# A change to a kernel

A Trainium2 kernel in Tile for eight cores. Each change is traced through the code before it is run; then its result is given, and at the end why.

## The inputs

From the reference program:

~~~python
D_MODEL = 2048
BATCH = 1
SEQ = 512
DEPTH = 1
CONV_GROUPS = 8
CONV_WIDTH = D_MODEL // 2
CONV_K = 3
SGU_GROUPS = 8
SGU_WIDTH = D_MODEL // 2
SGU_GROUP_DIM = SGU_WIDTH // SGU_GROUPS
CHUNK = 128
N_BRANCH = 2
BRANCH_WIDTH = CONV_WIDTH
D_IN = 3 * CONV_WIDTH + 2 * SGU_WIDTH + N_BRANCH * D_MODEL
N_EXPERT_GROUPS = 4
EXPERTS_PER_GROUP = 8
N_EXPERTS = N_EXPERT_GROUPS * EXPERTS_PER_GROUP
TOP_K = 2
D_EXPERT = D_MODEL // 4
MOE_BLOCK = 128
EPS = 1e-6
kernel_name = "hybrid_conv_sgu_hmoe_block"
_drawn_inputs = setup_float32
def setup_float32(seed: int = 0) -> dict:
    key = jax.random.key(0)
    ks = jax.random.split(key, 24)
    def nrm(k, shape, scale):
        return jax.random.normal(k, shape, jnp.float32) * scale
    d = D_MODEL
    return {
        "x": nrm(ks[0], (BATCH, SEQ, d), 1.0),
        "norm1_g": 1.0 + nrm(ks[1], (DEPTH, d), 0.02),
        "w_in": nrm(ks[2], (DEPTH, d, D_IN), d ** -0.5),
        "b_gate": nrm(ks[3], (DEPTH, N_BRANCH * d), 0.02),
        "conv_w": nrm(ks[4], (DEPTH, CONV_K, CONV_WIDTH), CONV_K ** -0.5),
        "ln_v_g": 1.0 + nrm(ks[5], (DEPTH, SGU_WIDTH), 0.02),
        "ln_v_b": nrm(ks[6], (DEPTH, SGU_WIDTH), 0.02),
        "sgu_w": nrm(ks[7], (DEPTH, SGU_GROUPS, CHUNK, CHUNK), CHUNK ** -0.5),
        "sgu_b": 1.0 + nrm(ks[8], (DEPTH, SGU_GROUPS, CHUNK), 0.02),
        "w_branch": nrm(ks[9], (DEPTH, N_BRANCH, BRANCH_WIDTH, d), BRANCH_WIDTH ** -0.5),
        "w_out": nrm(ks[10], (DEPTH, d, d), d ** -0.5),
        "norm2_g": 1.0 + nrm(ks[11], (DEPTH, d), 0.02),
        "router_g": nrm(ks[12], (DEPTH, d, N_EXPERT_GROUPS), d ** -0.5),
        "router_g_b": nrm(ks[13], (DEPTH, N_EXPERT_GROUPS), 0.01),
        "router_e": nrm(ks[14], (DEPTH, d, N_EXPERTS), d ** -0.5),
        "router_e_b": nrm(ks[15], (DEPTH, N_EXPERTS), 0.01),
        "w_gate": nrm(ks[16], (DEPTH, N_EXPERTS, d, D_EXPERT), d ** -0.5),
        "w_up": nrm(ks[17], (DEPTH, N_EXPERTS, d, D_EXPERT), d ** -0.5),
        "w_down": nrm(ks[18], (DEPTH, N_EXPERTS, D_EXPERT, d), D_EXPERT ** -0.5),
        "final_g": 1.0 + nrm(ks[19], (d,), 0.02),
    }
def setup_float32(seed=0):
    import zlib
    import numpy as np
    out = dict(_drawn_inputs(seed))
    spreads = {}
    factors = {'b_gate': 3.573,
     'ln_v_g': 18.981,
     'ln_v_b': 21.524,
     'sgu_b': 14.431,
     'router_g_b': 17.749,
     'router_e_b': 22.021,
     'final_g': 8.479,
     'norm2_g': 4.738}
    for name, (base, spread) in spreads.items():
        noise = np.random.default_rng([zlib.crc32(name.encode()), seed]).standard_normal(out[name].shape)
        drawn = base * np.exp(spread * noise) if base else spread * noise
        out[name] = __import__('jax').numpy.asarray(drawn.astype(out[name].dtype))
    for name, factor in factors.items():
        out[name] = (out[name] * factor).astype(out[name].dtype)
    return out
def setup_inputs():
    return {k: jnp.asarray(v).astype(jnp.bfloat16) for k, v in setup_float32(0).items()}
~~~

## The kernel

This version passes the check below. Lines that stand in the diff are not repeated here, as marked.

~~~python
import concourse.bass as bass
from concourse import mybir
from concourse.masks import make_identity
F32 = mybir.dt.float32
BF = mybir.dt.bfloat16
F16 = mybir.dt.float16
I32 = mybir.dt.int32
U32 = mybir.dt.uint32
AF = mybir.ActivationFunctionType
OP = mybir.AluOpType
AX = mybir.AxisListType
G = [list(range(8))]
KB = 1024
EPS = 1e-6
SC = 2.0 ** -6
ALL = ("core_a", "core_b", "hbm")
def input_shard_spec():
    return {
        "w_gate": (None, ALL, None, None),
        "w_up": (None, ALL, None, None),
        "w_down": (None, ALL, None, None),
        "w_branch": (None, None, None, ALL),
        "w_out": (None, None, ALL),
        "sgu_w": (None, ALL, None, None),
        "sgu_b": (None, ALL, None),
        "ln_v_g": (None, ALL),
        "ln_v_b": (None, ALL),
        "conv_w": (None, None, ALL),
    }
def kernel(tc, ins, outs):
    nc = tc.nc
    pid = nc.partition_id()
    V, S, T, P = nc.vector, nc.scalar, nc.tensor, nc.gpsimd
    ybuf = nc.dram_tensor("ybuf", [4, 8, 4, 128, 256], BF)
    loads = []
    def load(out, in_, depth=3, eng=None):
        d = (eng or nc.sync).dma_start(out=out, in_=in_)
        if depth and len(loads) >= depth:
            tc.add_manual_dep(
                d.ins, loads[-depth].ins.name,
                mybir.DependencyInfo(mybir.DependencyClass.Sync, mybir.DependencyReason.DATA),
                reason="bound the loads in flight")
        if depth:
            loads.append(d)
        return d
    win = ins["w_in"].rearrange("o (k p) n -> p (o k) n", p=128)
# ... lines 47 to 55 stand in the diff
            return cst.tile(shape, dt, name=name)
        st_all = ct("st_all", [128, 8, 24], F32)
        lg_all = ct("lg_all", [128, 8, 148], F32)
        id32 = ct("id32", [128, 128], F32)
        id16 = ct("id16", [128, 128], F16)
        rows = ct("rows", [40, 128], BF)
        cols = ct("cols", [128, 40], F32)
        lng = ct("lng", [128, 128], BF)
        lnb = ct("lnb", [128, 128], BF)
        g2bc = ct("g2bc", [128, 256], BF)
        fgbc = ct("fgbc", [128, 256], BF)
        rbias = ct("rbias", [128, 36], BF)
        rt = ct("rt", [128, 2, 36], BF)
        xmine = ct("xmine", [128, 4, 256], BF)
        wst = ct("wst", [128, 128], BF)
        wsT = ct("wsT", [128, 128], BF)
        sgb = ct("sgb", [1, 128], BF)
        ones_r = ct("ones_r", [1, 128], F16)
        ones_b = ct("ones_b", [128, 128], BF)
        tri = ct("tri", [128, 128], BF)
        iota128 = ct("iota128", [128, 128], F32)
        iota32 = ct("iota32", [128, 32], F32)
        dsc = ct("dsc", [128, 4], F32)
# ... lines 79 to 118 stand in the diff
        V.memset(ones_b[:], 1.0)
        P.affine_select(out=tri[:], in_=ones_b[:], pattern=[[1, 128]], compare_op=OP.is_gt, fill=0.0, base=0, channel_multiplier=-1)
        P.iota(iota128[:], pattern=[[1, 128]], base=0, channel_multiplier=0, allow_small_or_imprecise_dtypes=True)
        P.iota(iota32[:], pattern=[[1, 32]], base=0, channel_multiplier=0, allow_small_or_imprecise_dtypes=True)
        P.iota(dsc[:], pattern=[[-1, 4]], base=4, channel_multiplier=0, allow_small_or_imprecise_dtypes=True)
        nhalf = ct("nhalf", [128, 4], F32)
# ... lines 125 to 131 stand in the diff
                def mt(name, shape, dt, bufs=1):
# ... lines 133 to 172 stand in the diff
                vt = mt("vt", [128, 4, 128], F32)
                V.tensor_copy(out=vt[:].rearrange("p a b -> p (a b)"), in_=pvt[:])
                st = mt("st", [128, 4, 6], F32)
                for t in range(4):
                    V.bn_stats(out=st[:, t, :], in_=vt[:, t, :])
# ... lines 178 to 186 stand in the diff
                V.tensor_tensor(out=xc[:, 2:514], in0=pxa[:], in1=cpre[:], op=OP.mult)
                pb = proj(wins["b"])
                cv = bt("cv", [128, 512], F32, 150 * KB)
# ... lines 190 to 198 stand in the diff
                V.tensor_scalar(mv[:, :, 1], mv[:, :, 1], EPS, None, op0=OP.add)
                P.tensor_tensor(out=mv[:, :, 1], in0=mv[:, :, 1], in1=nhalf[:], op=OP.pow)
                for t in range(4):
# ... lines 202 to 261 stand in the diff
            a = bt("wg%d" % e, [128, 16, 512], BF, o)
            b = bt("wu%d" % e, [128, 16, 512], BF, o + 16 * KB)
# ... lines 264 to 274 stand in the diff
        with tc.collective(replica_groups=G, shared_outs=[ybuf[:], fin[:], ssf[:]], sems=6) as cc, \
                tc.sbuf_pool(name="moe", bufs=1) as mo:
            def mt(name, shape, dt, bufs=1):
                return mo.tile(shape, dt, name=name, tag=name, bufs=bufs)
            with tc.psum_pool(name="psR", bufs=1) as pr:
                lg = mt("lg", [128, 148], F32)
                V.tensor_reduce(out=lg[:], in_=lg_all[:].rearrange("p r f -> p f r"), axis=AX.X, op=OP.add)
                rstd = mt("rstd", [128, 4], F32)
                V.tensor_scalar(rstd[:], lg[:, 144:148], 1.0 / 2048, EPS * SC * SC, op0=OP.mult, op1=OP.add)
                P.tensor_tensor(out=rstd[:], in0=rstd[:], in1=nhalf[:], op=OP.pow)
                L = mt("L", [128, 4, 36], F32)
                V.tensor_tensor(out=L[:], in0=lg[:, 0:144].rearrange("p (t n) -> p t n", n=36), in1=rstd[:].unsqueeze(2).broadcast_to([128, 4, 36]), op=OP.mult)
                V.tensor_tensor(out=L[:], in0=L[:], in1=rbias[:].unsqueeze(1).broadcast_to([128, 4, 36]), op=OP.add)
                def first_max(src, n, dscore, name):
                    mxv = mt(name + "m", [128, 4], F32)
                    V.tensor_reduce(out=mxv[:], in_=src, axis=AX.X, op=OP.max)
                    oh = mt(name + "o", [128, 4, n], F32)
                    V.tensor_tensor(out=oh[:], in0=src, in1=mxv[:].unsqueeze(2).broadcast_to([128, 4, n]), op=OP.is_equal)
                    V.tensor_tensor(out=oh[:], in0=oh[:], in1=dscore.unsqueeze(1).broadcast_to([128, 4, n]), op=OP.mult)
                    m2 = mt(name + "n", [128, 4], F32)
                    V.tensor_reduce(out=m2[:], in_=oh[:], axis=AX.X, op=OP.max)
                    V.tensor_tensor(out=oh[:], in0=oh[:], in1=m2[:].unsqueeze(2).broadcast_to([128, 4, n]), op=OP.is_equal)
                    return mxv, oh
                gm, goh = first_max(L[:, :, 0:4], 4, dsc[:], "g")
                ex = mt("ex", [128, 4, 4], F32)
                V.tensor_tensor(out=ex[:], in0=L[:, :, 0:4], in1=gm[:].unsqueeze(2).broadcast_to([128, 4, 4]), op=OP.subtract)
                S.activation(out=ex[:], in_=ex[:], func=AF.Exp)
                gwt = mt("gwt", [128, 4], F32)
                V.tensor_reduce(out=gwt[:], in_=ex[:], axis=AX.X, op=OP.add)
                V.reciprocal(out=gwt[:], in_=gwt[:])
                el4 = mt("el4", [128, 4, 4, 8], F32)
                V.tensor_tensor(out=el4[:], in0=L[:, :, 4:36].rearrange("p t (g j) -> p t g j", j=8), in1=goh[:].unsqueeze(3).broadcast_to([128, 4, 4, 8]), op=OP.mult)
                es = mt("es", [128, 4, 8], F32)
                V.tensor_reduce(out=es[:], in_=el4[:].rearrange("p t g j -> p t j g"), axis=AX.X, op=OP.add)
                m1, o1 = first_max(es[:], 8, dsc8[:], "a")
                V.scalar_tensor_tensor(es[:], o1[:], -1e30, es[:], op0=OP.mult, op1=OP.add)
                m2, o2 = first_max(es[:], 8, dsc8[:], "b")
                w1 = mt("w1", [128, 4], F32)
                w2 = mt("w2", [128, 4], F32)
                V.tensor_tensor(out=w2[:], in0=m2[:], in1=m1[:], op=OP.subtract)
                S.activation(out=w2[:], in_=w2[:], func=AF.Exp)
                V.tensor_scalar(w1[:], w2[:], 1.0, None, op0=OP.add)
                V.reciprocal(out=w1[:], in_=w1[:])
                V.scalar_tensor_tensor(w1[:], w1[:], SC, gwt[:], op0=OP.mult, op1=OP.mult)
                V.tensor_tensor(out=w2[:], in0=w2[:], in1=w1[:], op=OP.mult)
                M1 = mt("M1", [128, 4, 4, 8], F32)
                M2 = mt("M2", [128, 4, 4, 8], F32)
                M = mt("M", [128, 4, 32], BF)
                for Mi, oi in ((M1, o1), (M2, o2)):
                    V.tensor_tensor(out=Mi[:], in0=goh[:].unsqueeze(3).broadcast_to([128, 4, 4, 8]), in1=oi[:].unsqueeze(2).broadcast_to([128, 4, 4, 8]), op=OP.mult)
                V.tensor_tensor(out=M[:], in0=M1[:].rearrange("p t g j -> p t (g j)"), in1=M2[:].rearrange("p t g j -> p t (g j)"), op=OP.add)
                pk = pr.tile([128, 5, 32], F32, name="pk")
                for t in range(5):
                    if t < 4:
                        T.matmul(pk[:, t, :], lhsT=tri[:], rhs=M[:, t, :], start=True, stop=(t == 0))
                    for u in range(t):
                        T.matmul(pk[:, t, :], lhsT=ones_b[:], rhs=M[:, u, :], start=(t == 4 and u == 0), stop=(u == t - 1))
                rk = mt("rk", [128, 5, 32], F32)
                V.tensor_copy(out=rk[:], in_=pk[:])
                cnt = mt("cnt", [1, 4], F32)
                cnti = mt("cnti", [1, 4], I32)
                V.tensor_scalar(cnt[:], rk[0:1, 4, bass.ds(pid * 4, 4)], 1.0, 128.0, op0=OP.max, op1=OP.min)
                V.tensor_copy(out=cnti[:], in_=cnt[:])
                r1 = mt("r1", [128, 4, 4], F32)
                V.tensor_scalar(r1[:], rk[:, 0:4, bass.ds(pid * 4, 4)], 1.0, None, op0=OP.add)
                V.tensor_tensor(out=r1[:], in0=r1[:], in1=M[:, :, bass.ds(pid * 4, 4)], op=OP.mult)
                V.tensor_scalar(r1[:], r1[:], -1.0, None, op0=OP.add)
                sel = mt("sel", [128, 4, 4, 128], BF)
                for e in range(4):
                    for t in range(4):
                        V.tensor_scalar(sel[:, e, t, :], iota128[:], r1[:, t, e:e + 1], rstd[:, t:t + 1], op0=OP.is_equal, op1=OP.mult)
                rowi = mt("rowi", [128, 4, 2], U32)
                for j, Mi in enumerate((M1, M2)):
                    Mv = Mi[:].rearrange("p t g j -> p t (g j)")
                    tm = mt("tm", [128, 4, 32], F32)
                    ro = mt("ro", [128, 4], F32)
                    hi = mt("hi", [128, 4], F32)
                    h2 = mt("h2", [128, 4], F32)
                    V.tensor_tensor(out=tm[:], in0=Mv, in1=rk[:, 0:4, :], op=OP.mult)
                    V.tensor_reduce(out=ro[:], in_=tm[:], axis=AX.X, op=OP.add)
                    V.tensor_scalar(hi[:], ro[:], 128.0, 3968.0, op0=OP.is_ge, op1=OP.mult)
                    for lim in (256.0, 384.0):
                        V.tensor_scalar(h2[:], ro[:], lim, 3968.0, op0=OP.is_ge, op1=OP.mult)
                        V.tensor_tensor(out=hi[:], in0=hi[:], in1=h2[:], op=OP.add)
                    V.tensor_tensor(out=ro[:], in0=ro[:], in1=hi[:], op=OP.add)
                    V.tensor_tensor(out=tm[:], in0=Mv, in1=iota32[:].unsqueeze(1).broadcast_to([128, 4, 32]), op=OP.mult)
                    V.tensor_reduce(out=hi[:], in_=tm[:], axis=AX.X, op=OP.add)
                    V.scalar_tensor_tensor(rowi[:, :, j], hi[:], 128.0, ro[:], op0=OP.mult, op1=OP.add)
            with tc.psum_pool(name="psB", bufs=1) as pb:
# ... lines 364 to 371 stand in the diff
                    rn = T.value_load(cnti[0:1, e:e + 1], min_val=1, max_val=128)
                    sr = T.shape_register(e)
                    T.move_shape([sr], [[(1, rn)]])
                    srs.append(sr)
                def select(e):
                    sr = srs[e]
                    for q in range(4):
                        for k4 in range(4):
                            k = q * 4 + k4
                            for t in range(4):
                                T.matmul(psel[q][:, k4, :].shape_from_register(sr), lhsT=hTok[:, k // 2, t, (k % 2) * 128:(k % 2 + 1) * 128],
                                         rhs=sel[:, e, t, :].shape_from_register(sr), start=(t == 0), stop=(t == 3))
                        (V.tensor_copy if q % 2 else S.copy)(out=xsel[:, e, q * 4:(q + 1) * 4, :], in_=psel[q][:])
                def expert(e):
                    sr = srs[e]
                    for w, p in ((wg, pgu[0]), (wu, pgu[1])):
                        for j in range(4):
                            for k in range(16):
                                T.matmul(p[:, j, :].shape_from_register(sr), lhsT=w[e][:, k, j * 128:(j + 1) * 128],
                                         rhs=xsel[:, e, k, :].shape_from_register(sr), start=(k == 0), stop=(k == 15))
                    sg = mt("sg", [128, 4, 128], F32)
                    hT = mt("hT", [128, 4, 128], BF, 2)
                    S.activation(out=sg[:], in_=pgu[0][:], func=AF.Silu)
                    V.tensor_tensor(out=hT[:], in0=pgu[1][:], in1=sg[:], op=OP.mult)
                    ye = bt("ye%d" % e, [128, 4, 512], BF, (160 + 4 * (e % 2)) * KB)
                    for n in range(4):
                        p = pdn[n % 2]
                        for j in range(4):
                            T.matmul(p[:], lhsT=hT[:, j, :], rhs=wd[e][:, j, n * 512:(n + 1) * 512], start=(j == 0), stop=(j == 3))
                        (V.tensor_copy if n % 2 else S.copy)(out=ye[:, n, :], in_=p[:])
                    cc.remote_dma_broadcast_einops(ybuf[0, :, e], ye[:].rearrange("p a (b c) -> p (a b) c", c=256), remote_sem=cc.sems[e], rearrange="R p S c -> S R p c")
                    cc.wait_inc(cc.sems[e], 16, acquire=[ybuf[0, :, e]])
                for e in range(4):
                    select(e)
                for e in range(4):
                    expert(e)
                fout = bt("fout", [128, 4, 256], BF, 168 * KB)
                pss = mt("pss", [128, 4], F32)
                jk = mt("jk", [128, 256], BF)
                yrows = ybuf[:].rearrange("a b c p f -> (a b c p) f")
                gt = [[bt("gt%d%d" % (t, j), [128, 256], BF, 170 * KB + 512 * (2 * t + j)) for j in range(2)] for t in range(4)]
                for t in range(4):
                    for j, w in enumerate((w1, w2)):
                        P.indirect_dma_start(out=gt[t][j][:], out_offset=None, in_=yrows,
                                             in_offset=bass.IndirectOffsetOnAxis(ap=rowi[:, t, j:j + 1], axis=0))
                        V.scalar_tensor_tensor(h[:, t, :], gt[t][j][:], w[:, t:t + 1], h[:, t, :], op0=OP.mult, op1=OP.add)
                    S.activation(out=jk[:], in_=h[:, t, :], func=AF.Square, accum_out=pss[:, t:t + 1])
                    V.tensor_tensor(out=fout[:, t, :], in0=h[:, t, :], in1=fgbc[:], op=OP.mult)
                cc.remote_dma_broadcast_einops(ssf[:], pss[:], remote_sem=cc.sems[4], repeat="R p f -> S p R f")
                cc.wait_inc(cc.sems[4], 16, acquire=[ssf[:]])
                cc.remote_dma_broadcast_einops(fin[:], fout[:].rearrange("p t c -> p (t c)"), remote_sem=cc.sems[5], repeat="R p f -> S p R f")
                cc.wait_inc(cc.sems[5], 16, acquire=[fin[:]])
                rs = mt("rs", [128, 4], F32)
                V.tensor_reduce(out=rs[:], in_=ssf[:].rearrange("p r t -> p t r"), axis=AX.X, op=OP.add)
                V.tensor_scalar(rs[:], rs[:], 1.0 / 2048, EPS * SC * SC, op0=OP.mult, op1=OP.add)
                P.tensor_tensor(out=rs[:], in0=rs[:], in1=nhalf[:], op=OP.pow)
                o = bt("o", [128, 4, 8, 256], BF, 64 * KB)
                orr = outs[0].rearrange("o (t p) d -> p (o t) d", p=128)
                fv = fin[:].rearrange("p r (t c) -> p t r c", c=256)
                for t in range(4):
                    if t % 2:
                        S.activation(out=o[:, t], in_=fv[:, t], func=AF.Copy, scale=rs[:, t:t + 1])
                    else:
                        V.tensor_scalar(o[:, t], fv[:, t], rs[:, t:t + 1], None, op0=OP.mult)
                    nc.sync.dma_start(out=orr[:, t, :], in_=o[:, t].rearrange("p r c -> p (r c)"))
~~~

## The check

Each version is built for the chip and then run in the instruction-level simulator with its race detector on. The run must end, and the outputs must be finite and agree with the reference within bounds. A version can fail by a data race, a semaphore race, a deadlock, NaN or inf, wrong values, a read of memory that it has not written, or a refusal by the build. The simulator fills memory that was never written with NaN and refuses most reads of bytes that still belong to an earlier tile. Tile gives a tile its slot at its first write; tiles of one tag take their slots in the order in which the code first writes them, while other ready work may be reordered; a deadlock over slots is found when the kernel is built. The race detector takes semaphore waits and drains, with what follows from them, as order. Queue order serves between TensorE's matmuls and transposes, except in the row-tile case below; on another engine it does not order a compute instruction's write after an earlier compute instruction's read, whatever the distance. It also counts as data races, when nothing orders them, two engines on one PSUM bank and 32-partition quadrant, reads included; two matmuls from different row tiles of one tiling mode into one bank and quadrant; and two Pool instructions in which different Q7 cores both read or both write the same 16 partitions, the cores being counted from each operand's start partition. A wait on an engine's compute instruction covers its earlier compute instructions. Most reads of SBUF or PSUM bytes last written under another tensor's name are refused, padding included.

## Change 1, to the kernel above

~~~diff
--- before.py
+++ after.py
@@ -47,9 +47,9 @@
     with tc.sbuf_pool(name="big", bufs=1) as big, tc.sbuf_pool(name="cst", bufs=1) as cst:
         def bt(name, shape, dt, off):
             return big.tile(shape, dt, name=name, offset=off)
-        x_tok = bt("x_tok", [128, 4, 2048], BF, 48 * KB)
-        junk = bt("junk", [128, 2048], BF, 64 * KB)
-        y_all = bt("y_all", [128, 8, 2, 512], F16, 96 * KB)
+        x_tok = bt("x_tok", [128, 4, 2048], BF, 0)
+        y_all = bt("y_all", [128, 8, 2, 512], F16, 48 * KB)
+        xnT = bt("xnT", [128, 16, 512], F16, 96 * KB)
         m_all = bt("m_all", [128, 8, 2, 512], F16, 112 * KB)
         hTok = bt("hTok", [128, 8, 4, 256], BF, 160 * KB)
         def ct(name, shape, dt):
@@ -79,40 +79,40 @@
         h = ct("h", [128, 4, 256], F32)
         prt = ct("prt", [128, 148], F32)
         xr = ins["x"].rearrange("o (t p) d -> p (o t) d", p=128)
-        for t in range(4):
-            load(x_tok[:, t, :], xr[:, t, :], depth=0)
         A = nc.scalar
         V.memset(rows[:], 0.0)
         A.dma_start(out=rows[0:16, :], in_=ins["norm1_g"].rearrange("o (k p) -> (o k) p", p=128))
+        offs = {"v": 4096, "u": 3072, "c": 0, "a": 2048, "b": 1024}
+        wins = {n: bt("win_%s" % n, [128, 16, 128], BF, (16 + 4 * i) * KB) for i, n in enumerate("vucab")}
+        for c in range(4):
+            load(x_tok[:, :, c * 512:(c + 1) * 512], xr[:, :, c * 512:(c + 1) * 512], depth=0)
+            load(wins["v"][:, c * 4:(c + 1) * 4, :], win[:, c * 4:(c + 1) * 4, bass.ds(pid * 128 + 4096, 128)], depth=0)
+        for n in "ucab":
+            load(wins[n][:], win[:, :, bass.ds(pid * 128 + offs[n], 128)])
         for r in range(2):
             A.dma_start(out=rows[32 + 2 * r:34 + 2 * r, :],
                         in_=ins["b_gate"][0:1, bass.ds(pid * 256 + 2048 * r, 256)].rearrange("o (k p) -> (o k) p", p=128))
         A.dma_start(out=rows[36:39, :], in_=ins["conv_w"].rearrange("o k p -> (o k) p"))
-        A.dma_start(out=wst[:], in_=ins["sgu_w"].rearrange("o g t s -> t (o g s)"))
-        A.dma_start(out=sgb[:], in_=ins["sgu_b"].rearrange("o g t -> o (g t)"))
-        A.dma_start(out=lng[:], in_=ins["ln_v_g"].broadcast_to([128, 128]))
-        A.dma_start(out=lnb[:], in_=ins["ln_v_b"].broadcast_to([128, 128]))
-        wins = {}
-        offs = {"v": 4096, "u": 3072, "c": 0, "a": 2048, "b": 1024}
-        for i, n in enumerate("vucab"):
-            wins[n] = bt("win_%s" % n, [128, 16, 128], BF, (80 + 4 * i if i < 4 else 128) * KB)
-            load(wins[n][:], win[:, :, bass.ds(pid * 128 + offs[n], 128)])
+        P.dma_start(out=wst[:], in_=ins["sgu_w"].rearrange("o g t s -> t (o g s)"))
+        P.dma_start(out=sgb[:], in_=ins["sgu_b"].rearrange("o g t -> o (g t)"))
+        P.dma_start(out=lng[:], in_=ins["ln_v_g"].broadcast_to([128, 128]))
+        P.dma_start(out=lnb[:], in_=ins["ln_v_b"].broadcast_to([128, 128]))
         gw = []
         for r in range(2):
-            w = bt("wing%d" % r, [128, 16, 256], BF, (132 + 8 * r) * KB)
+            w = bt("wing%d" % r, [128, 16, 256], BF, (64 + 8 * r) * KB)
             load(w[:], win[:, :, bass.ds(pid * 256 + 5120 + 2048 * r, 256)])
             gw.append(w)
         w_br = bt("w_br", [128, 16, 256], BF, 80 * KB)
         load(w_br[:], ins["w_branch"].rearrange("o r (k p) n -> p (o r k) n", p=128))
-        w_out = bt("w_out", [128, 16, 256], BF, 152 * KB)
+        w_out = bt("w_out", [128, 16, 256], BF, 128 * KB)
         load(w_out[:], ins["w_out"].rearrange("o (k p) n -> p (o k) n", p=128))
-        A.dma_start(out=xmine[:], in_=xr[:, :, bass.ds(pid * 256, 256)])
-        A.dma_start(out=g2bc[:], in_=ins["norm2_g"][0:1, bass.ds(pid * 256, 256)].broadcast_to([128, 256]))
-        A.dma_start(out=fgbc[:], in_=ins["final_g"].rearrange("(o d) -> o d", o=1)[0:1, bass.ds(pid * 256, 256)].broadcast_to([128, 256]))
-        A.dma_start(out=rbias[:, 0:4], in_=ins["router_g_b"][0:1, :].broadcast_to([128, 4]))
-        A.dma_start(out=rbias[:, 4:36], in_=ins["router_e_b"][0:1, :].broadcast_to([128, 32]))
-        A.dma_start(out=rt[:, :, 0:4], in_=ins["router_g"][0, bass.ds(pid * 256, 256), :].rearrange("(k p) n -> p k n", p=128))
-        A.dma_start(out=rt[:, :, 4:36], in_=ins["router_e"][0, bass.ds(pid * 256, 256), :].rearrange("(k p) n -> p k n", p=128))
+        P.dma_start(out=xmine[:], in_=xr[:, :, bass.ds(pid * 256, 256)])
+        P.dma_start(out=g2bc[:], in_=ins["norm2_g"][0:1, bass.ds(pid * 256, 256)].broadcast_to([128, 256]))
+        P.dma_start(out=fgbc[:], in_=ins["final_g"].rearrange("(o d) -> o d", o=1)[0:1, bass.ds(pid * 256, 256)].broadcast_to([128, 256]))
+        P.dma_start(out=rbias[:, 0:4], in_=ins["router_g_b"][0:1, :].broadcast_to([128, 4]))
+        P.dma_start(out=rbias[:, 4:36], in_=ins["router_e_b"][0:1, :].broadcast_to([128, 32]))
+        P.dma_start(out=rt[:, :, 0:4], in_=ins["router_g"][0, bass.ds(pid * 256, 256), :].rearrange("(k p) n -> p k n", p=128))
+        P.dma_start(out=rt[:, :, 4:36], in_=ins["router_e"][0, bass.ds(pid * 256, 256), :].rearrange("(k p) n -> p k n", p=128))
         make_identity(nc, id32[:])
         V.tensor_copy(out=id16[:], in_=id32[:])
         V.memset(ones_r[:], 1.0)
@@ -125,7 +125,7 @@
         V.memset(nhalf[:], -0.5)
         dsc8 = ct("dsc8", [128, 8], F32)
         P.iota(dsc8[:], pattern=[[-1, 8]], base=8, channel_multiplier=0, allow_small_or_imprecise_dtypes=True)
-        with tc.collective(replica_groups=G, shared_outs=[st_all[:], y_all[:], m_all[:], lg_all[:], hTok[:]], sems=6) as cc:
+        with tc.collective(replica_groups=G, shared_outs=[st_all[:], y_all[:], m_all[:], lg_all[:], hTok[:]], sems=10) as cc:
             with tc.sbuf_pool(name="mix", bufs=1) as mx, tc.psum_pool(name="psA", bufs=1) as pa:
                 def ps(shape=[128, 512], dt=F32, tag="ps", bufs=6):
                     return pa.tile(shape, dt, name=tag, tag=tag, bufs=bufs)
@@ -133,40 +133,66 @@
                     return mx.tile(shape, dt, name=name, tag=name, bufs=bufs)
                 idb = mt("idb", [128, 128], BF)
                 V.tensor_copy(out=idb[:], in_=id32[:])
-                pt = ps([128, 512], BF, "pst", 2)
-                T.transpose(pt[:, 0:40], rows[:], idb[0:40, 0:40])
-                V.tensor_copy(out=cols[:], in_=pt[:, 0:40])
+                def small_cols(r0, r1):
+                    pt = ps([128, 512], BF, "pst", 2)
+                    T.transpose(pt[:, 0:r1 - r0], rows[r0:r1, :], idb[r0:r1, r0:r1])
+                    V.tensor_copy(out=cols[:, r0:r1], in_=pt[:, 0:r1 - r0])
+                small_cols(0, 16)
+                junk = bt("junk", [128, 512], BF, 144 * KB)
+                ssc = mt("ssc", [128, 4, 4], F32)
+                ss = mt("ss", [128, 4], F32)
+                pv = ps()
+                for c in range(4):
+                    for k in range(4 * c, 4 * c + 4):
+                        p = ps([128, 512], BF, "pst", 2)
+                        for t in range(4):
+                            T.transpose(p[:, t * 128:(t + 1) * 128], x_tok[:, t, k * 128:(k + 1) * 128], idb[:])
+                        if k % 4 == 3:
+                            S.activation(out=xnT[:, k, :], in_=p[:], func=AF.Copy, scale=cols[:, k:k + 1])
+                        else:
+                            V.tensor_scalar(xnT[:, k, :], p[:], cols[:, k:k + 1], None, op0=OP.mult)
+                        T.matmul(pv[:], lhsT=wins["v"][:, k, :], rhs=xnT[:, k, :], start=(k == 0), stop=(k == 15))
+                    for t in range(4):
+                        S.activation(out=junk[:], in_=x_tok[:, t, c * 512:(c + 1) * 512], func=AF.Square, accum_out=ssc[:, t, c:c + 1])
+                V.tensor_reduce(out=ss[:], in_=ssc[:], axis=AX.X, op=OP.add)
+                V.tensor_scalar(ss[:], ss[:], 1.0 / 2048, EPS, op0=OP.mult, op1=OP.add)
+                P.tensor_tensor(out=ss[:], in0=ss[:], in1=nhalf[:], op=OP.pow)
+                diag = bt("diag", [128, 4, 128], F32, 144 * KB)
+                ones32 = bt("ones32", [128, 128], F32, 146 * KB)
+                V.memset(ones32[:], 1.0)
+                for t in range(4):
+                    V.tensor_scalar(diag[:, t, :], id32[:], ss[:, t:t + 1], None, op0=OP.mult)
+                prb = ps()
+                T.matmul(prb[:], lhsT=ones32[:], rhs=diag[:].rearrange("p a b -> p (a b)"), start=True, stop=True)
+                rbc = mt("rbc", [128, 512], F32)
+                rbc2 = bt("rbc2", [128, 512], F32, 148 * KB)
+                V.tensor_copy(out=rbc[:], in_=prb[:])
+                V.tensor_tensor(out=rbc2[:], in0=rbc[:], in1=rbc[:], op=OP.mult)
+                small_cols(32, 39)
                 pt = ps([128, 512], BF, "pst", 2)
                 T.transpose(pt[:, 0:128], wst[:], idb[:])
                 V.tensor_copy(out=wst[:], in_=pt[:, 0:128])
                 P.affine_select(out=wsT[:], in_=wst[:], pattern=[[1, 128]], compare_op=OP.is_ge, fill=0.0, base=0, channel_multiplier=-1)
-                ss = mt("ss", [128, 4], F32)
-                diag = bt("diag", [128, 4, 128], F16, 148 * KB)
-                for t in range(4):
-                    S.activation(out=junk[:], in_=x_tok[:, t, :], func=AF.Square, accum_out=ss[:, t:t + 1])
-                    V.tensor_scalar(ss[:, t:t + 1], ss[:, t:t + 1], 1.0 / 2048, EPS, op0=OP.mult, op1=OP.add)
-                    P.tensor_tensor(out=ss[:, t:t + 1], in0=ss[:, t:t + 1], in1=nhalf[:, 0:1], op=OP.pow)
-                    V.tensor_scalar(diag[:, t, :], id32[:], ss[:, t:t + 1], None, op0=OP.mult)
-                xnT = bt("xnT", [128, 16, 512], F16, 64 * KB)
-                for k in range(16):
-                    p = ps()
-                    for t in range(4):
-                        T.matmul(p[:, t * 128:(t + 1) * 128], lhsT=x_tok[:, t, k * 128:(k + 1) * 128], rhs=diag[:, t, :], start=True, stop=True)
-                    if k % 2:
-                        V.tensor_scalar(xnT[:, k, :], p[:], cols[:, k:k + 1], None, op0=OP.mult)
-                    else:
-                        S.activation(out=xnT[:, k, :], in_=p[:], func=AF.Copy, scale=cols[:, k:k + 1])
                 def proj(w, c0=0):
                     p = ps()
                     for k in range(16):
                         T.matmul(p[:], lhsT=w[:, k, c0:c0 + 128], rhs=xnT[:, k, :], start=(k == 0), stop=(k == 15))
                     return p
-                pv = proj(wins["v"])
-                gv = mt("f0", [128, 512], F32)
-                S.activation(out=gv[:], in_=pv[:], func=AF.Gelu_apprx_tanh)
+                gs = {}
+                def gate(d, r):
+                    pg = proj(gw[r], d * 128)
+                    g = bt("g%d%d" % (d, r), [128, 512], F16, (88 + 2 * d + r) * KB)
+                    tg = mt("tg", [128, 512], F32, 2)
+                    V.tensor_tensor(out=tg[:], in0=pg[:], in1=rbc[:], op=OP.mult)
+                    S.activation(out=g[:], in_=tg[:], func=AF.Sigmoid, bias=cols[:, 32 + 2 * r + d:33 + 2 * r + d])
+                    gs[d, r] = g
+                gv = mt("tg", [128, 512], F32, 2)
+                V.tensor_tensor(out=gv[:], in0=pv[:], in1=rbc[:], op=OP.mult)
+                S.activation(out=gv[:], in_=gv[:], func=AF.Gelu_apprx_tanh)
                 pu = proj(wins["u"])
-                gu = mt("f1", [128, 512], F32)
-                S.activation(out=gu[:], in_=pu[:], func=AF.Gelu_apprx_tanh)
+                gu = mt("gu", [128, 512], F32)
+                V.tensor_tensor(out=gu[:], in0=pu[:], in1=rbc[:], op=OP.mult)
+                S.activation(out=gu[:], in_=gu[:], func=AF.Gelu_apprx_tanh)
                 pvt = ps()
                 for t in range(4):
                     T.transpose(pvt[:, t * 128:(t + 1) * 128], gv[:, t * 128:(t + 1) * 128], id32[:])
@@ -178,9 +204,12 @@
                 cc.remote_dma_broadcast_einops(st_all[:], st[:].rearrange("p a b -> p (a b)"), remote_sem=cc.sems[0], repeat="R p f -> S p R f")
                 cc.wait_inc(cc.sems[0], 16, acquire=[st_all[:]])
                 y = mt("y", [128, 2, 512], F16)
+                def send_y(r):
+                    cc.remote_dma_broadcast_einops(y_all[:, :, r, :], y[:, r, :], remote_sem=cc.sems[1 + r], repeat="R p f -> S p R f")
+                    cc.wait_inc(cc.sems[1 + r], 16, acquire=[y_all[:, :, r, :]])
                 pc = proj(wins["c"])
-                cpre = mt("f0", [128, 512], F32)
-                S.copy(out=cpre[:], in_=pc[:])
+                cpre = bt("cpre", [128, 512], F32, 152 * KB)
+                V.tensor_tensor(out=cpre[:], in0=pc[:], in1=rbc2[:], op=OP.mult)
                 pxa = proj(wins["a"])
                 xc = mt("xc", [128, 514], F32)
                 V.memset(xc[:, 0:2], 0.0)
@@ -190,9 +219,9 @@
                 V.tensor_scalar(cv[:], xc[:, 0:512], cols[:, 36:37], None, op0=OP.mult)
                 V.scalar_tensor_tensor(cv[:], xc[:, 1:513], cols[:, 37:38], cv[:], op0=OP.mult, op1=OP.add)
                 V.scalar_tensor_tensor(cv[:], xc[:, 2:514], cols[:, 38:39], cv[:], op0=OP.mult, op1=OP.add)
-                V.scalar_tensor_tensor(y[:, 0, :], pb[:], SC, cv[:], op0=OP.mult, op1=OP.mult)
+                V.tensor_tensor(out=cv[:], in0=cv[:], in1=rbc[:], op=OP.mult)
                 mv = mt("mv", [128, 4, 2], F32)
-                vh = bt("vh", [128, 4, 128], F16, 149 * KB)
+                vh = bt("vh", [128, 4, 128], F16, 154 * KB)
                 sta = st_all[:].rearrange("p r (t s) -> p r t s", s=6)
                 for t in range(4):
                     V.bn_aggr(out=mv[:, t, :], in_=sta[:, :, t, :])
@@ -202,60 +231,59 @@
                     V.tensor_scalar(vt[:, t, :], vt[:, t, :], mv[:, t, 0:1], mv[:, t, 1:2], op0=OP.subtract, op1=OP.mult)
                 V.tensor_tensor(out=vt[:], in0=vt[:], in1=lng[:].unsqueeze(1).broadcast_to([128, 4, 128]), op=OP.mult)
                 V.tensor_tensor(out=vh[:], in0=vt[:], in1=lnb[:].unsqueeze(1).broadcast_to([128, 4, 128]), op=OP.add)
+                V.scalar_tensor_tensor(y[:, 0, :], pb[:], SC, cv[:], op0=OP.mult, op1=OP.mult)
+                send_y(0)
                 pm = ps()
                 for t in range(4):
                     T.matmul(pm[:, t * 128:(t + 1) * 128], lhsT=vh[:, t, :], rhs=wsT[:], start=True, stop=False)
                     T.matmul(pm[:, t * 128:(t + 1) * 128], lhsT=ones_r[:], rhs=sgb[:], start=False, stop=True)
                 V.scalar_tensor_tensor(y[:, 1, :], pm[:], SC, gu[:], op0=OP.mult, op1=OP.mult)
-                cc.remote_dma_broadcast_einops(y_all[:].rearrange("p a b c -> p a (b c)"), y[:].rearrange("p a b -> p (a b)"), remote_sem=cc.sems[1], repeat="R p f -> S p R f")
-                cc.wait_inc(cc.sems[1], 16, acquire=[y_all[:]])
-                gs = {}
+                send_y(1)
                 for d in range(2):
                     for r in range(2):
-                        pg = proj(gw[r], d * 128)
-                        g = bt("g%d%d" % (d, r), [128, 512], F16, (88 + 2 * d + r) * KB)
-                        S.activation(out=g[:], in_=pg[:], func=AF.Sigmoid, bias=cols[:, 32 + 2 * r + d:33 + 2 * r + d])
-                        gs[d, r] = g
-                m = bt("m", [128, 2, 512], F16, 64 * KB)
+                        gate(d, r)
+                m = bt("m", [128, 2, 512], F16, 136 * KB)
                 for d in range(2):
                     tmp = []
                     for r in range(2):
                         pbr = ps()
                         for k in range(8):
                             T.matmul(pbr[:], lhsT=w_br[:, r * 8 + k, d * 128:(d + 1) * 128], rhs=y_all[:, k, r, :], start=(k == 0), stop=(k == 7))
-                        tt = bt("br%d%d" % (d, r), [128, 512], F32, (66 + 4 * d + 2 * r) * KB)
+                        tt = bt("br%d" % r, [128, 512], F32, (138 + 2 * r) * KB)
                         V.tensor_tensor(out=tt[:], in0=pbr[:], in1=gs[d, r][:], op=OP.mult)
                         tmp.append(tt)
                     V.tensor_tensor(out=m[:, d, :], in0=tmp[0][:], in1=tmp[1][:], op=OP.add)
-                    cc.remote_dma_broadcast_einops(m_all[:, :, d, :], m[:, d, :], remote_sem=cc.sems[2 + d], repeat="R p f -> S p R f")
-                    cc.wait_inc(cc.sems[2 + d], 16, acquire=[m_all[:, :, d, :]])
-                hg = bt("hg", [128, 4, 256], F16, 148 * KB)
-                hb = bt("hb", [128, 4, 256], BF, 150 * KB)
-                hgT = bt("hgT", [128, 2, 512], F16, 128 * KB)
-                jh = bt("jh", [128, 256], BF, 130 * KB)
+                    cc.remote_dma_broadcast_einops(m_all[:, :, d, :], m[:, d, :], remote_sem=cc.sems[3 + d], repeat="R p f -> S p R f")
+                    cc.wait_inc(cc.sems[3 + d], 16, acquire=[m_all[:, :, d, :]])
+                hg = bt("hg", [128, 4, 256], F16, 152 * KB)
+                hb = bt("hb", [128, 4, 256], BF, 154 * KB)
+                hgT = bt("hgT", [128, 2, 512], F16, 156 * KB)
+                jh = bt("jh", [128, 256], BF, 158 * KB)
                 V.tensor_scalar(xmine[:], xmine[:], SC, None, op0=OP.mult)
-                lgv = prt[:, 0:144].rearrange("p (t n) -> p t n", n=36)
                 pl = ps()
-                for t in range(4):
-                    ph = ps()
-                    for d in range(2):
+                phs = [ps() for t in range(4)]
+                for d in range(2):
+                    for t in range(4):
                         for r in range(8):
-                            T.matmul(ph[:, 0:256], lhsT=m_all[:, r, d, t * 128:(t + 1) * 128], rhs=w_out[:, 2 * r + d, :], start=(d + r == 0), stop=(d + r == 8))
+                            T.matmul(phs[t][:, 0:256], lhsT=m_all[:, r, d, t * 128:(t + 1) * 128], rhs=w_out[:, 2 * r + d, :], start=(d + r == 0), stop=(d + r == 8))
+                for t in range(4):
+                    ph = phs[t]
                     V.tensor_tensor(out=h[:, t, :], in0=ph[:, 0:256], in1=xmine[:, t, :], op=OP.add)
+                    V.tensor_tensor(out=hg[:, t, :], in0=h[:, t, :], in1=g2bc[:], op=OP.mult)
                     S.activation(out=jh[:], in_=h[:, t, :], func=AF.Square, accum_out=prt[:, 144 + t:145 + t])
-                    V.tensor_tensor(out=hg[:, t, :], in0=h[:, t, :], in1=g2bc[:], op=OP.mult)
-                    V.tensor_copy(out=hb[:, t, :], in_=hg[:, t, :])
                     pt = ps([128, 512], F16, "pst", 2)
                     for d in range(2):
                         T.transpose(pt[:, d * 128:(d + 1) * 128], hg[:, t, d * 128:(d + 1) * 128], id16[:])
                     S.copy(out=hgT[:, :, t * 128:(t + 1) * 128], in_=pt[:, 0:256].rearrange("p (d c) -> p d c", d=2))
+                    V.tensor_copy(out=hb[:, t, :], in_=hg[:, t, :])
                     for d in range(2):
                         T.matmul(pl[:, t * 36:(t + 1) * 36], lhsT=hgT[:, d, t * 128:(t + 1) * 128], rhs=rt[:, d, :], start=(d == 0), stop=(d == 1))
-                V.tensor_copy(out=prt[:, 0:144], in_=pl[:, 0:144])
-                cc.remote_dma_broadcast_einops(lg_all[:], prt[:], remote_sem=cc.sems[4], repeat="R p f -> S p R f")
-                cc.wait_inc(cc.sems[4], 16, acquire=[lg_all[:]])
-                cc.remote_dma_broadcast_einops(hTok[:].rearrange("p r t c -> p r (t c)"), hb[:].rearrange("p t c -> p (t c)"), remote_sem=cc.sems[5], repeat="R p f -> S p R f")
-                cc.wait_inc(cc.sems[5], 16, acquire=[hTok[:]])
+                    if t == 3:
+                        V.tensor_copy(out=prt[:, 0:144], in_=pl[:, 0:144])
+                        cc.remote_dma_broadcast_einops(lg_all[:], prt[:], remote_sem=cc.sems[5], repeat="R p f -> S p R f")
+                        cc.wait_inc(cc.sems[5], 16, acquire=[lg_all[:]])
+                    cc.remote_dma_broadcast_einops(hTok[:, :, t, :], hb[:, t, :], remote_sem=cc.sems[6 + t], repeat="R p f -> S p R f")
+                    cc.wait_inc(cc.sems[6 + t], 16, acquire=[hTok[:, :, t, :]])
         wg, wu, wd = [], [], []
         for e in range(4):
             o = 48 * KB * (e % 3)
@@ -264,11 +292,11 @@
             c = bt("wd%d" % e, [128, 4, 2048], BF, o + 32 * KB)
             for w, n in ((a, "w_gate"), (b, "w_up")):
                 src = ins[n][0, e].rearrange("(k p) n -> p k n", p=128)
-                for hf in range(2):
-                    load(w[:, hf * 8:(hf + 1) * 8, :], src[:, hf * 8:(hf + 1) * 8, :])
+                for q in range(4):
+                    load(w[:, q * 4:(q + 1) * 4, :], src[:, q * 4:(q + 1) * 4, :])
             src = ins["w_down"][0, e].rearrange("(k p) n -> p k n", p=128)
-            for hf in range(2):
-                load(c[:, hf * 2:(hf + 1) * 2, :], src[:, hf * 2:(hf + 1) * 2, :])
+            for q in range(4):
+                load(c[:, q:q + 1, :], src[:, q:q + 1, :])
             wg.append(a), wu.append(b), wd.append(c)
         fin = bt("fin", [128, 8, 1024], BF, 48 * KB)
         ssf = ct("ssf", [128, 8, 4], F32)
@@ -364,8 +392,6 @@
                 psel = [pb.tile([128, 4, 128], F32, name="psel%d" % i) for i in range(4)]
                 pgu = [pb.tile([128, 4, 128], F32, name="pgu%d" % i) for i in range(2)]
                 pdn = [pb.tile([128, 512], F32, name="pdn%d" % i) for i in range(2)]
-                for p in psel + pgu:
-                    V.memset(p[:], 0.0)
                 xsel = bt("xsel", [128, 4, 16, 128], BF, 144 * KB)
                 srs = []
                 for e in range(4):
~~~

### Trace

1. Hunks in diff order.
- x_tok to 0 KB, y_all to 48, new xnT at 96; the early junk is gone.
- Loads reordered: x by 512-column chunks, wins at 16 + 4i KB, gw at 64 and 72, w_out at 128; small loads move to the Pool queue.
- sems=6 becomes 10.
- New front: small_cols, per-chunk transposes into tag "pst", pv accumulated across chunks, ssc, diag, ones32, prb, rbc, rbc2, gate.
- cpre at 152, vh at 154, send_y on sems 1 and 2.
- m sends on sems 3 and 4, m at 136, br0/br1 at 138/140, hg/hb/hgT/jh at 152 to 158.5, four phs tiles, lg on sem 5, hTok on 6 to 9.
- Expert weight loads split in four.
- The memset of psel and pgu is removed.

2. Do the new offsets overlap while live? x_tok takes 4·2048·2 = 16 KB, 0 to 16. The wins take 16 to 36. y_all takes 48 to 64, gw 64 to 80, w_br 80 to 88, g00 to g11 88 to 92. xnT takes 96 to 112, m_all 112 to 128, w_out 128 to 136, m 136 to 138, br 138 to 142. junk is 1 KB at 144, diag 2 KB at 144 (after junk), ones32 at 146 to 146.5, rbc2 148 to 150, cv 150 to 152, cpre 152 to 154, vh 154 to 155. hg, hb and hgT reuse 152 to 158 after those. hTok is 160 to 176. Reuse is only diag over junk, hg over cpre and hb over vh, where Tile orders a new tile behind the old one's accessors. Each of the remote targets y_all, m_all and hTok has no earlier tenant, so a peer's early write strikes nothing.

3. Does small_cols read unwritten bytes? `V.memset(rows[:], 0.0)` covers all 40 rows before the DMAs. small_cols(0, 16) writes cols 0..15, small_cols(32, 39) writes 32..38. The readers use k in 0..15, bias 32 + 2r + d up to 35, and 36 to 38. Both operands of the second call start at partition 32, and `idb[r0:r1, r0:r1]` is the diagonal block. Nothing outside is read.

4. Does pv survive interleaving with transposes? pv is a "ps" tile in its own bank, with start at k = 0 and stop at k = 15; the transposes go to "pst" banks. By the Trainium skill's PSUM page a transpose's clearing stays in its own 2 KiB bank, so pv's bits stand. At c = 0, k = 0..3 reads wins["v"] k 0..3 and x_tok columns 0..511, both from chunk 0; c = 3 ends at k = 15. The transposes write BF from BF.

5. Is the deferred normalisation right? xnT holds x·g without rstd. prb = ones32ᵀ·diag puts ss[t, token] in every partition, so rbc is rstd per token column. v, u and the gates multiply by rbc before the nonlinearity. For the convolution, c·a carries two factors, supplied by rbc2 in cpre; the shifted sum then gets b's one factor through `cv = cv*rbc`. Each tap keeps its own token's rstd² since cpre scales before the shift. This balances.

6. Can PSUM slots deadlock? Tag "ps" has 6, "pst" 2: eight banks. pl and phs are 5 tiles; phs are written first, pl later, all within six slots. In the front, pv plus prb plus pu need three. Tag "tg" has two slots: gv is finished with at the transposes into pvt, before the gates recycle it. No cycle shows.

7. Are the semaphores distinct? 0 for st, 1 and 2 for y, 3 and 4 for m, 5 for lg, 6..9 for hTok: ten, matching `sems=10`. Each is raised by one broadcast and waited at 16, as the earlier sends do. The acquire slices match the written slices, and hTok's four t slices cover the tile.

8. Do the changed head loops write before they are read? prt columns 0..143 are copied from pl at t == 3, after all four t groups in the code; columns 144..147 come from accum_out. hb[:, t] is copied before its send. ssc is filled at all 16 entries before the reduce.

9. Do the weight splits cover? wg: 4·4 = 16 k; wd: four single j. Complete.

10. What did the removed `for p in psel + pgu: V.memset(p[:], 0.0)` supply? In select, the output is `psel[q][:, k4, :].shape_from_register(sr)` with sr = [(1, rn)], and rn comes from cnti, the count clamped to 1..128. A matmul thus writes columns 0..rn−1 of each 128-column block. The reader is `(V.tensor_copy if q % 2 else S.copy)(out=xsel[...], in_=psel[q][:])`, all 4·128 columns. With 512 tokens and top 2 there are 1024 assignments over 32 experts, a mean of 32, so most experts have rn far below 128. For e = 0 with rn = 32, say, columns 32..127 of each block have no writer named psel.

11. Who last wrote those bytes? psel 4, pgu 2 and pdn 2 fill all eight banks, and the earlier pools psA (6 + 2 banks) and psR's pk used them. Those columns hold old tiles' data or were never written; either way psel did not write them. Does any other line fill psel before the read? The printed lines show none between its tile call and select's copy. Lines between 364 and 371 otherwise show only tile calls and xsel.

12. Could every core escape? It would need rn = 128 for every expert; 32·128 = 4096 exceeds 1024. The same gap follows at `S.activation(out=sg[:], in_=pgu[0][:], func=AF.Silu)` and at pgu[1], but the psel copy comes first.

13. Weighing: the layout, semaphores, slots and arithmetic closed. The full-width psel copy over partly written columns happens on every schedule; it should be refused as a read of bytes not written by this tile, before any value reaches an output.

Verdict before the run: it reads memory that it has not written, or goes out of bounds (chance of passing: 4 in 100).

### Result

The version read memory that it had not written, or went out of bounds.

~~~text
concourse.bass_interp.WorkerFailure: Worker process crashed during simulation: 1 (exit code 1), 4 (exit code 1), 5 (exit code 1), 6 (exit code 1), 7 (exit code 1), 8 (exit code 1)
Worker 1 raised RuntimeError: Attempt to read data for psum tensor psel0_955 (id: 46) accessed memory that's potentially conflicting with
- pst_327 (line 131, id: 18)
- pk_878 (line 354, id: 45)
(The other workers' errors are in this exception's `raised`, a
~~~

## Trying a fix

Steps 10 and 11 found this fault: the read of psel0_955 is `select`'s full-width copy, and the conflicting tenants are pst_327, made at line 131, and pk_878 at line 354. The message is cut after these. Restoring the deleted memset also covers pgu in `expert`.

~~~diff
--- before.py
+++ after.py
@@ -393,4 +393,6 @@
                 pgu = [pb.tile([128, 4, 128], F32, name="pgu%d" % i) for i in range(2)]
                 pdn = [pb.tile([128, 512], F32, name="pdn%d" % i) for i in range(2)]
+                for p in psel + pgu:
+                    V.memset(p[:], 0.0)
                 xsel = bt("xsel", [128, 4, 16, 128], BF, 144 * KB)
                 srs = []
~~~

Six memsets write all 512 columns of psel and pgu under their own names before the first register-shaped matmul, so the copies and the Silu read only written, finite words. No slot or byte is added, and Tile orders the matmuls behind the memsets. The rest of the change stays. What could remain is a fault that the crash hid in the tail or a race in the new front, though the reported workers reached `select`. Chance of passing: 88 in 100.

The patched version passed the check.

The run confirms the restored memset; whether the moved buffers and new sends are safe beyond this check it does not show, and the patched version was not run on a chip. The patch cures the fault: the padding columns hold zeros or an earlier expert's values. It gives up the change's removal of these fills and lets the first matmuls wait for them. The forecast's "the reported workers reached `select`" goes too far: only Worker 1's read is printed.

## Why change 1 failed

The deciding rule, from the check's text, is that most reads of SBUF or PSUM bytes last written under another tensor's name are refused. Before the change the memset gave every column to psel and pgu.

By the code a chip would not be harmed (not run). Later matmuls take only `rn` columns of `xsel`. Stale columns of `hT` become only token rows of `ye` from `rn` up, which the gather skips.

The trace in hindsight. The trace's verdict was right, and steps 10 and 11 decided it. Step 2 is false at "Reuse is only diag over junk, hg over cpre and hb over vh". The expert tiles at `o = 48 * KB * (e % 3)` also lie over these buffers: expert 0 takes 0 to 48 KB over `x_tok` and the `wins`, expert 1 takes 48 to 96 over `y_all`, `gw` and `w_br`, expert 2 takes 96 to 144. The first run settles the doubt in step 11 whether another line fills psel in time: none does. The pgu reads in step 12 were not reached in the printed error, and the patched version fills both, so no run tested them alone. Step 12 is false that an escape needs `rn` = 128 for every expert: once a core's first expert has written all 128 columns, they bear psel's name for its later experts too. A count of 128 for the first expert on each of the eight cores would do, and 8·128 = 1024 does not exceed the total, so that sum rules nothing out; the error shows that it did not hold on every core.

To carry over. When a change drops the initial fill of a PSUM tile, compare the columns its matmuls write under a register shape with the columns the evacuation reads, and ask under which tile's name the rest was last written.
